# A change to a kernel

A Trainium2 kernel in raw Bass. Each change is traced through the code before it is run; then its result is given, and at the end why.

## The inputs

From the reference program:

~~~python
D_MODEL = 1024
BATCH = 1
SEQ = 256
DEPTH = 2
CHUNK = 64
N_META = 16
BLOCK = 128
N_MIXERS = 3
HEAD_DIM = 64
N_HEADS = D_MODEL // HEAD_DIM
N_KV_HEADS = 4
KV_GROUP = N_HEADS // N_KV_HEADS
KV_DIM = N_KV_HEADS * HEAD_DIM
WINDOW = 128
WINDOW_CHUNKS = WINDOW // CHUNK
ROPE_THETA = 10000.0
D_LRU = D_MODEL
LRU_BLOCK = 256
N_LRU_BLOCKS = D_LRU // LRU_BLOCK
CONV_WIDTH = 4
LRU_C = 8.0
D_FF = 2816
RMS_EPS = 1e-6
N_SB = len(range(0, DEPTH, N_MIXERS))
N_SWA = len(range(1, DEPTH, N_MIXERS))
N_LRU = len(range(2, DEPTH, N_MIXERS))
kernel_name = "hybrid_chunk_causal_sb_swa_rglru_macaron"
_drawn_inputs = setup_inputs
def setup_inputs(seed: int = 0) -> dict:
    key = jax.random.key(seed)
    ks = jax.random.split(key, 20)
    def nrm(k, shape, fan_in):
        return jax.random.normal(k, shape, jnp.float32) * fan_in ** -0.5
    u = jax.random.uniform(ks[18], (N_LRU, D_LRU), jnp.float32, minval=0.9, maxval=0.999)
    a_base = u ** (1.0 / LRU_C)
    lru_lambda = jnp.log(a_base) - jnp.log1p(-a_base)
    return {
        "x": jax.random.normal(ks[0], (BATCH, SEQ, D_MODEL), jnp.float32),
        "meta_tokens": jax.random.normal(ks[1], (N_META, D_MODEL), jnp.float32),
        "norm_g": 1.0 + 0.05 * jax.random.normal(ks[2], (DEPTH, 6, D_MODEL), jnp.float32),
        "ffn_w_gate": nrm(ks[3], (DEPTH, 2, D_MODEL, D_FF), D_MODEL),
        "ffn_w_up": nrm(ks[4], (DEPTH, 2, D_MODEL, D_FF), D_MODEL),
        "ffn_w_down": nrm(ks[5], (DEPTH, 2, D_FF, D_MODEL), D_FF),
        "sb_w_in": nrm(ks[6], (N_SB, D_MODEL, 3 * D_MODEL), D_MODEL),
        "sb_w_out": nrm(ks[7], (N_SB, D_MODEL, D_MODEL), D_MODEL),
        "swa_w_in": nrm(ks[8], (N_SWA, D_MODEL, D_MODEL + 2 * KV_DIM), D_MODEL),
        "swa_sinks": 0.5 * jax.random.normal(ks[9], (N_SWA, N_HEADS), jnp.float32),
        "swa_w_out": nrm(ks[10], (N_SWA, D_MODEL, D_MODEL), D_MODEL),
        "lru_w_in": nrm(ks[11], (N_LRU, D_MODEL, 2 * D_LRU), D_MODEL),
        "lru_conv_w": nrm(ks[12], (N_LRU, CONV_WIDTH, D_LRU), CONV_WIDTH),
        "lru_conv_b": 0.01 * jax.random.normal(ks[13], (N_LRU, D_LRU), jnp.float32),
        "lru_w_a": nrm(ks[14], (N_LRU, N_LRU_BLOCKS, LRU_BLOCK, LRU_BLOCK), LRU_BLOCK),
        "lru_b_a": 0.01 * jax.random.normal(ks[15], (N_LRU, D_LRU), jnp.float32),
        "lru_w_x": nrm(ks[16], (N_LRU, N_LRU_BLOCKS, LRU_BLOCK, LRU_BLOCK), LRU_BLOCK),
        "lru_b_x": 0.01 * jax.random.normal(ks[17], (N_LRU, D_LRU), jnp.float32),
        "lru_lambda": lru_lambda,
        "lru_w_out": nrm(ks[19], (N_LRU, D_LRU, D_MODEL), D_LRU),
    }
def setup_inputs(seed=0):
    import zlib
    import numpy as np
    out = dict(_drawn_inputs(seed))
    spreads = {}
    factors = {'swa_sinks': 8.0}
    for name, (base, spread) in spreads.items():
        noise = np.random.default_rng([zlib.crc32(name.encode()), seed]).standard_normal(out[name].shape)
        drawn = base * np.exp(spread * noise) if base else spread * noise
        out[name] = __import__('jax').numpy.asarray(drawn.astype(out[name].dtype))
    for name, factor in factors.items():
        out[name] = (out[name] * factor).astype(out[name].dtype)
    return out
~~~

## The kernel

This version passes the check below. Parts that the changes do not touch are left out, as marked.

~~~python
from contextlib import ExitStack
import numpy as np
import concourse.bass as bass
from concourse import mybir
P = 128
D = 1024
KT = D // P
SEQ = 256
META = 16
L = META + SEQ
DEPTH = 2
FF = 2816
HD = 64
NH = D // HD
# ... lines 15 to 21 left out
PW = 2048
RAW_SLOTS = 2
SLOTS = 4
HALF = PW // 2
SB_KEY = [0, 128, L - P]
SB_Q0 = [0, 128, 256]
SB_COL = [16, 288, 0]
SB_W = 432
SB_PAD = P - 16
SW_TOKENS = [list(range(144)), list(range(META)) + list(range(80, L))]
SW_RUNS = [(0, 0, 144), (144, 0, META), (160, 80, 192)]
SW_KEYS = [len(t) for t in SW_TOKENS]
SW_COL = [0, 144]
SW_W = 352
SW_WIN = [(0, 0, 0), (0, 16, 112), (1, 0, 0), (1, 80, 48)]
SWA_PANELS = [4, 0, 1, 2, 3, 5]
SW_EXP, SW_LAG = 5, 8
CONST = {}
_at = 0
for _n, _w in (("ident", P), ("ones", P), ("mask_sb", SB_W), ("tri", P), ("mask_sw", SW_W),
               ("rot", P), ("cos", L), ("sin", L)):
    CONST[_n] = (_at, _at + _w)
    _at += _w
CONST_W = _at
FEW = 2 * P
F32 = mybir.dt.float32
F32R = mybir.dt.float32r
ALU = mybir.AluOpType
ACT = mybir.ActivationFunctionType
AX = mybir.AxisListType
class Sub:
    def __init__(self, u, kind, g0, n_in, n_out, t_in, t_out):
        self.u, self.kind, self.g0, self.n_in, self.n_out = u, kind, g0, n_in, n_out
        self.layer, self.part = u // 3, u % 3
        self.pre = (self.layer * 6 + 2 * self.part) * KT
        self.post = self.pre + KT
        self.t_in, self.t_out = t_in, t_out
        self.factor = 1.0 if self.part == 1 else 0.5
        self.g_out = g0 + n_in
        self.end = g0 + n_in + n_out
def plan():
    subs, g = [], 0
    for u, (kind, n_in, n_out) in enumerate([("ffn", 22, 11), ("sb", 12, 4), ("ffn", 22, 11),
                                             ("ffn", 22, 11), ("swa", 6, 4), ("ffn", 22, 11)]):
        subs.append(Sub(u, kind, g, n_in, n_out, META if u == 5 else 0, META if u >= 4 else 0))
        g += n_in + n_out
    return subs, g
SUBS, PANELS = plan()
BANK_IN = [(0, 1), (2, 3), (4, 5), (6, 7)]
BANK_OUT = [4, 5, 6, 7, 0, 1, 2, 3]
BANK_POST, BANK_PRE = 6, 7
ROT_BANK = [4, 6, 4, 6, 4]
# ... lines 74 to 81 stand in the diff
            return ctx.enter_context(nc.sbuf_tensor(name, shape, dt))
        def sem(name):
            return ctx.enter_context(nc.semaphore(name))
        ps = ctx.enter_context(nc.psum_tensor("ps", [P, 8, 512], F32))
        const = sb("const", [P, CONST_W])
        raw = sb("raw", [P, RAW_SLOTS, PW])
        w_hi = sb("w_hi", [P, SLOTS, PW], F32R)
        w_lo = sb("w_lo", [P, SLOTS, PW], F32R)
        xT = sb("xT", [P, KT, L])
        y_hi = sb("y_hi", [P, KT, L], F32R)
        y_lo = sb("y_lo", [P, KT, L], F32R)
        fT = sb("fT", [P, KT, L])
        sq = sb("sq", [P, KT, L])
        gains = sb("gains", [P, DEPTH * 6 * KT])
        sinks = sb("sinks", [P, NH])
        rms_inv = sb("rms_inv", [P, L])
        pre_ms = sb("pre_ms", [P, L])
        pre_ln = sb("pre_ln", [P, L])
        eps_ms = sb("eps_ms", [P, L])
# ... lines 101 to 108 stand in the diff
            h_hi = ffn_sb("h_hi", [P, FF // P, L], F32R)
            h_lo = ffn_sb("h_lo", [P, FF // P, L], F32R)
            act = ffn_sb("act", [P, 2, 2, L])
            hid = ffn_sb("hid", [P, 2, 2, L])
        with ExitStack() as over:
            def mix_sb(name, shape, dt=F32):
                return over.enter_context(nc.sbuf_tensor(name, shape, dt))
            qkv = mix_sb("qkv", [P, 3 * KT, L])
            v_tok = mix_sb("v_tok", [P, 3, D])
# ... lines 118 to 137 left out
            inv = swa_sb("inv", [P, 2, 2, GROUP])
        def cst(name, rows=P, a=0, b=None):
            lo, hi = CONST[name]
# ... lines 141 to 161 stand in the diff
        hh_ready = sem("hh_ready")
        hl_ready = sem("hl_ready")
        f_done = sem("f_done")
# ... lines 165 to 173 left out
        x_ready = sem("x_ready")
# ... lines 175 to 210 left out
        stat = sem("stat")
        den_ready = sem("den_ready")
        inv_ready = sem("inv_ready")
        snk_sum = sem("snk_sum")
        snk_exp = sem("snk_exp")
# ... lines 216 to 224 stand in the diff
        def steps(eng, n, body):
            if n >= 8:
                with eng.Fori(0, n // 4) as it:
                    for i in range(4):
                        body(i, it)
                rest = range(n // 4 * 4, n)
            else:
                rest = range(n)
            for i in rest:
                body(i, 0)
        def n_split(t):
            return min(t.n_out - 1, PANELS - t.g_out - SLOTS)
# ... lines 237 to 291 stand in the diff
            nc.gpsimd.memset(sp[:, :, 0:SB_PAD], 0.0).then_inc(pad_zero, 1)
            nc.gpsimd.memset(w[:, :, 0:SB_PAD], 0.0).then_inc(pad_zero, 1)
            pool.wait_ge(const_in_sem, 16)
            for b in range(5):
# ... lines 296 to 300 left out
                nc.gpsimd.tensor_tensor(rot_c[:], qkv[:, 2 * b:2 * b + 2, :],
                                        spread(cst("cos"), 2, 0), ALU.mult).then_inc(rc_ready, 1)
                if b == 2:
                    pool.wait_ge(proj_drained, drained_before[4] + 6)
                    pool.wait_ge(win_zero, 1)
                    for n, (c, k0, zero) in enumerate(SW_WIN):
                        tokens = SW_TOKENS[c][k0 + zero:k0 + P]
                        cut = [i for i in range(len(tokens)) if i == 0 or tokens[i] != tokens[i - 1] + 1] + [len(tokens)]
                        for i0, i1 in zip(cut, cut[1:]):
                            cp = nc.gpsimd.tensor_copy(v_win[:, :, n, zero + i0:zero + i1],
                                                       qkv[:, 10:12, tokens[i0]:tokens[i0] + i1 - i0])
                        cp.then_inc(win_ready, 1)
        @block.scalar
        def _(a):
# ... lines 315 to 334 stand in the diff
                    nc.scalar.activation(fT[:, 4 * c:4 * c + 4, t0:L], xT[:, 4 * c:4 * c + 4, t0:L],
                                         ACT.Square).then_inc(x_sq, 1)
                conv_hi(SUBS[b].g0 + 3)
                a.wait_ge(pre_var, b + 1)
                nc.scalar.activation(pre_ln[:, t0:L], pre_ms[:, t0:L], ACT.Ln).then_inc(pre_log, 1)
                a.wait_ge(pre_log, b + 1)
# ... lines 341 to 356 stand in the diff
                    base = pairs_before[t.u]
                    def in_step(i, it):
                        conv_hi(t.g0 + i + 4, it)
# ... lines 360 to 364 left out
                        else:
                            a.wait_ge(h_ready, base + j + 1 + 2 * it)
                            nc.scalar.copy(h_hi[:, bass.ds(2 * j + 4 * it, 2), t.t_in:L],
                                           hid[:, j % 2, :, t.t_in:L]).then_inc(hh_ready, 1)
                    steps(a, 22, in_step)
                elif t.kind == "sb":
# ... lines 371 to 373 left out
                    for n in range(0, 6, 2):
                        a.wait_ge(v_turned, n + 1)
                        nc.scalar.copy(v_tok[:, n // 2, 0:512], ps[:, 2 + n, :]).then_inc(v_saved_a, 1)
                    for st in range(NH + 5):
# ... lines 378 to 387 left out
                        if st >= 5 and (st - 5) % 2 == 1:
                            q = (st - 5) // 2
                            a.wait_ge(o_done, 2 * q + 2)
                            nc.scalar.copy(y_hi[:, q, :], ps[:, 4 + q % 2, 0:L]).then_inc(oh_ready, 1)
                    conv_hi(t.g_out + 3)
                else:
# ... lines 394 to 414 left out
                    def save_o(q):
                        a.wait_ge(o_done, NH + 2 * q + 2)
                        nc.scalar.copy(y_hi[:, q, META:L], ps[:, 6 + q % 2, 0:256]).then_inc(oh_ready, 1)
                    for st in range(NH + SW_LAG + 3):
                        h = st - SW_LAG
                        if 0 <= h < NH:
                            a.wait_ge(pt_done, h + 1)
                            if h >= 2:
                                a.wait_ge(o_done, NH + h - 1)
                            nc.scalar.copy(p_t[:, h % 2], ps[:, 4 + h % 2, :]).then_inc(pt_saved, 1)
# ... lines 425 to 440 left out
                def save_f(n):
                    b0 = BANK_OUT[2 * n]
                    nc.scalar.copy(fT[:, 2 * n:2 * n + 2, t0:L], ps[:, b0:b0 + 2, t0:L]).then_inc(f_saved, 1)
                for n in range(3):
                    a.wait_ge(f_done, KT * k + 2 * n + 2)
                    b0 = BANK_OUT[2 * n]
                    nc.scalar.activation(sq[:, 2 * n:2 * n + 2, t0:L], ps[:, b0:b0 + 2, t0:L], ACT.Square)\
# ... lines 448 to 450 left out
                for d in range(6, 8):
                    a.wait_ge(f_done, KT * k + d + 1)
                    nc.scalar.activation(sq[:, d, t0:L], ps[:, BANK_OUT[d], t0:L], ACT.Square).then_inc(f_sq, 1)
                save_f(2)
                a.wait_ge(post_sum, k + 1)
                nc.scalar.activation(post_ln[:, t0:L], ps[:, BANK_POST, t0:L], ACT.Ln,
                                     scale=t.factor ** -2 / D).then_inc(post_log, 1)
                a.wait_ge(post_log, k + 1)
# ... lines 459 to 468 stand in the diff
                if g >= PANELS:
                    return
                for c in range(2):
                    part = slice(c * HALF, (c + 1) * HALF)
                    v.wait_ge(hi_ready, 2 * g + c + 1 + 8 * it)
                    nc.vector.tensor_tensor(w_lo[:, g % SLOTS, part], raw[:, g % RAW_SLOTS, part],
                                            w_hi[:, g % SLOTS, part].bitcast(F32), ALU.subtract).then_inc(lo_ready, 1)
            def y_low(b, d):
                t0 = SUBS[b].t_in
                v.wait_ge(yh_ready, KT * b + d + 1)
                nc.vector.scalar_tensor_tensor(
                    out=y_lo[:, d, t0:L], in0=xT[:, d, t0:L],
                    scalar=gains[:, SUBS[b].pre + d:SUBS[b].pre + d + 1],
                    in1=y_hi[:, d, t0:L].bitcast(F32), op0=ALU.mult, op1=ALU.subtract).then_inc(yl_ready, 1)
            def pre_norm(b):
# ... lines 484 to 486 left out
                for n, m in enumerate((4, 2, 1)):
                    nc.vector.tensor_tensor(fT[:, 0:m, t0:L], fT[:, 0:m, t0:L], fT[:, m:2 * m, t0:L],
                                            ALU.add).then_inc(x_acc, 1)
                    v.wait_ge(x_acc, 3 * b + n + 1)
                conv_lo(t.g0 + 3)
                v.wait_ge(pre_sum, b + 1)
                nc.vector.tensor_scalar(pre_ms[:, t0:L], ps[:, BANK_PRE, t0:L], 1.0 / D, EPS,
                                        ALU.mult, ALU.add).then_inc(pre_var, 1)
                v.wait_ge(pre_var, b + 1)
                nc.vector.tensor_scalar(eps_ms[:, t0:L], pre_ms[:, t0:L], EPS, None, ALU.mult).then_inc(eps_ready, 1)
# ... lines 497 to 510 stand in the diff
            for t in SUBS:
                if t.kind == "ffn":
                    base = pairs_before[t.u]
                    t0 = t.t_in
                    def in_step(i, it):
                        j = i // 2
                        b0 = BANK_IN[i % 4][0]
                        v.wait_ge(panel_done, t.g0 + i + 1 + 4 * it)
# ... lines 519 to 534 left out
                else:
# ... lines 536 to 545 left out
                    def drain(i, it):
                        b0 = BANK_IN[i % 4][0]
                        v.wait_ge(panel_done, t.g0 + i + 1 + 4 * it)
                        nc.vector.tensor_tensor(qkv[:, bass.ds(2 * i + 8 * it, 2), :], ps[:, b0:b0 + 2, 0:L],
                                                spread(rms_inv, 2, 0), ALU.mult).then_inc(proj_drained, 1)
                        if t.kind == "swa" and i == 3:
                            v.wait_ge(const_in_sem, 16)
# ... lines 553 to 561 left out
                    steps(v, 8 if t.kind == "sb" else 0, drain)
                    for i in range(8 if t.kind == "sb" else 0, t.n_in):
                        drain(i, 0)
                if t.kind == "sb":
                    v.wait_ge(const_in_sem, 16)
# ... lines 567 to 605 left out
                elif t.kind == "swa":
                    v.wait_ge(const_in_sem, 16)
                    def mask_scores(h):
# ... lines 609 to 612 left out
                        nc.vector.scalar_tensor_tensor(out=s[:, gq % 3, h % GROUP], in0=ps[:, h % 4, 0:SW_W],
                                                       scalar=SCALE, in1=cst("mask_sw"), op0=ALU.mult,
                                                       op1=ALU.add).then_inc(s_ready, 1)
                    def maxima(gq, half):
                        q, hs = gq % 2, slice(2 * half, 2 * half + 2)
                        v.wait_ge(s_ready, GROUP * gq + 2 * half + 2)
                        for c in range(2):
                            nc.vector.tensor_reduce(top[:, q, c, hs],
                                                    s[:, gq % 3, hs, SW_COL[c]:SW_COL[c] + SW_KEYS[c]],
                                                    AX.X, ALU.max).then_inc(stat, 1)
                    def sink_maxima(gq):
                        q = gq % 2
                        v.wait_ge(stat, 5 * gq + 4)
                        sk = sinks[:, GROUP * gq:GROUP * gq + GROUP].unsqueeze(1).broadcast_to([P, 2, GROUP])
                        nc.vector.tensor_tensor(top[:, q], top[:, q], sk, ALU.max).then_inc(stat, 1)
                        v.wait_ge(stat, 5 * gq + 5)
                        nc.vector.tensor_scalar(neg[:, q], top[:, q], -1.0, None, ALU.mult).then_inc(top_ready, 1)
                        v.wait_ge(top_ready, gq + 1)
                        nc.vector.tensor_tensor(snk[:, q], neg[:, q], sk, ALU.add).then_inc(snk_sum, 1)
                    def normalise(gq, half):
                        q, hs = gq % 2, slice(2 * half, 2 * half + 2)
                        v.wait_ge(snk_exp, gq + 1)
                        v.wait_ge(p_exp, 8 * gq + 4 * half + 4)
                        nc.vector.tensor_tensor(den[:, q, :, hs], tot[:, q, :, hs], snk[:, q, :, hs], ALU.add)\
                            .then_inc(den_ready, 1)
                        v.wait_ge(den_ready, 2 * gq + half + 1)
                        nc.vector.reciprocal(inv[:, q, :, hs], den[:, q, :, hs]).then_inc(inv_ready, 1)
                        v.wait_ge(inv_ready, 2 * gq + half + 1)
# ... lines 641 to 645 left out
                    def save_o(q):
                        v.wait_ge(oh_ready, 8 + q + 1)
                        nc.vector.tensor_tensor(y_lo[:, q, META:L], ps[:, 6 + q % 2, 0:256],
                                                y_hi[:, q, META:L].bitcast(F32), ALU.subtract).then_inc(ol_ready, 1)
# ... lines 650 to 674 left out
                if t.kind == "ffn":
                    nc.vector.scalar_tensor_tensor(out=sq[:, 0, t0:L], in0=eps_ms[:, t0:L], scalar=float(KT),
                                                   in1=sq[:, 0, t0:L], op0=ALU.mult, op1=ALU.add).then_inc(f_acc, 1)
# ... lines 678 to 682 left out
                nc.vector.tensor_tensor(sq[:, 0:2, t0:L], sq[:, 0:2, t0:L], sq[:, 4:6, t0:L],
                                        ALU.add).then_inc(f_acc, 1)
                v.wait_ge(f_acc, 4 * k + 3)
                nc.vector.tensor_tensor(sq[:, 0, t0:L], sq[:, 0, t0:L], sq[:, 1, t0:L], ALU.add).then_inc(f_acc, 1)
                for d in range(6, 8):
                    v.wait_ge(f_sq, 5 * k + d - 2)
                    nc.vector.tensor_copy(fT[:, d, t0:L], ps[:, BANK_OUT[d], t0:L]).then_inc(f_saved2, 1)
                v.wait_ge(post_ready, k + 1)
                v.wait_ge(f_saved, 3 * k + 3)
                v.wait_ge(f_saved2, 2 * k + 2)
# ... lines 693 to 699 stand in the diff
                for d in range(KT):
                    if d > 0:
                        u_of(d + 1)
                    v.wait_ge(u_ready, KT * k + d + 1)
                    nc.vector.scalar_tensor_tensor(out=xT[:, d, t0:L], in0=scaled[:, d % 2, t0:L],
                                                   scalar=gains[:, t.post + d:t.post + d + 1],
                                                   in1=xT[:, d, t0:L], op0=ALU.mult,
                                                   op1=ALU.add).then_inc(x_ready, 1)
# ... lines 708 to 714 stand in the diff
                        u_of(1)
                    elif t.u < 5:
                        y_low(t.u + 1, d - 1)
# ... lines 718 to 727 stand in the diff
                pc = slice(col, col + P)
# ... lines 729 to 749 stand in the diff
                for k in range(KT):
                    if k == KT - 1 and t.u:
                        pe.wait_ge(x_acc, 3 * t.u + 3)
# ... lines 753 to 760 stand in the diff
                            if k in (0, 4):
                                pe.wait_ge(lo_ready, 2 * g + 1 + k // 4)
# ... lines 763 to 769 left out
                        pe.wait_ge(yl_ready, KT * t.u + k + 1)
# ... lines 771 to 776 left out
                    else:
                        pe.wait_ge(yl_ready, KT * t.u + k + 1)
                        for i in range(head):
                            g = t.g0 + i
                            for c in range(2):
                                mm = three(ps[:, BANK_IN[i][c], t0:L], g % SLOTS, 256 * k + P * c,
                                           y_hi[:, k, t0:L], y_lo[:, k, t0:L], False, True)
                            mm.then_inc(panel_done, 1)
                def in_panel(i, it):
                    g = t.g0 + i
                    pe.wait_ge(lo_ready, 2 * g + 2 + 8 * it)
# ... lines 788 to 796 left out
                    for c in range(2):
                        for k in range(KT):
                            mm = three(ps[:, BANK_IN[i % 4][c], t0:L], g % SLOTS, 256 * k + P * c,
                                       y_hi[:, k, t0:L], y_lo[:, k, t0:L], k == 0, k == KT - 1)
                    mm.then_inc(panel_done, 1)
                def rotate(b):
                    if b == 0:
                        pe.wait_ge(const_in_sem, 16)
# ... lines 805 to 807 left out
                    for c in range(2):
                        mm = nc.tensor.matmul(ps[:, ROT_BANK[b] + c, 0:L], cst("rot"), qkv[:, 2 * b + c, :],
                                              start=True, stop=True)
                    mm.then_inc(rot_done, 1)
# ... lines 812 to 817 stand in the diff
                in_panel(3, 0)
                if t.kind == "swa":
# ... lines 820 to 824 left out
                else:
                    steps(pe, t.n_in - 4, lambda i, it: in_panel(i + 4, it))
                if t.kind == "sb":
                    qd = drained_before[t.u]
                    def scores(h):
# ... lines 830 to 832 left out
                        for n in (2, 0, 1):
                            k0, width = SB_KEY[n], max(L - SB_Q0[n], P)
                            queries = qkv[r, h // 2:h // 2 + 2, :].rearrange("p a t -> p (a t)")
                            mm = nc.tensor.matmul(ps[:, h % 2, SB_COL[n]:SB_COL[n] + width],
                                                  qkv[r, KT + h // 2, k0:k0 + P],
                                                  queries[:, SB_Q0[n]:SB_Q0[n] + width], start=True, stop=True)
                        mm.then_inc(z_done, 1)
                    def running_sums(h):
# ... lines 841 to 846 left out
                        for n, m in ((2, 2), (0, 0), (0, 1), (0, 2), (1, 1), (1, 2)):
                            at, src = SB_COL[n] + SB_Q0[m] - SB_Q0[n], SB_PAD + SB_COL[m]
                            back = SB_PAD if m == 2 and n < 2 else 0
                            width = max(L - SB_Q0[m], P) - back
                            mm = nc.tensor.matmul(ps[:, 2 + h % 2, at - back:at + width],
# ... lines 852 to 854 left out
                        mm.then_inc(c_done, 1)
                    def values(h):
# ... lines 857 to 864 left out
                        for n in range(3):
                            back = SB_PAD if n == 2 else 0
                            src = SB_PAD + SB_COL[n]
                            mm = nc.tensor.matmul(ps[r, 4 + q % 2, SB_Q0[n] - back:L],
# ... lines 869 to 871 left out
                        mm.then_inc(o_done, 1)
                    pe.wait_ge(const_in_sem, 16)
# ... lines 874 to 877 left out
                    for n in range(6):
                        for c in range(4):
                            mm = nc.tensor.transpose(
                                ps[:, 2 + n, P * c:P * c + P],
                                qkv[:, 2 * KT + 4 * (n % 2) + c, SB_KEY[n // 2]:SB_KEY[n // 2] + P], cst("ident"))
                        mm.then_inc(v_turned, 1)
# ... lines 884 to 890 left out
                elif t.kind == "swa":
                    def scores(h):
# ... lines 893 to 899 left out
                        for c in range(2):
                            mm = nc.tensor.matmul(ps[:, h % 4, SW_COL[c]:SW_COL[c] + SW_KEYS[c]],
                                                  qkv[r, 2 + h // 2, META + P * c:META + P * c + P],
                                                  kd[r, kv, SW_COL[c]:SW_COL[c] + SW_KEYS[c]], start=True, stop=True)
                        mm.then_inc(s_done, 1)
                    def turn(h):
# ... lines 906 to 911 left out
                        for n, (c, k0, _) in enumerate(SW_WIN):
                            mm = nc.tensor.transpose(ps[:, 4 + h % 2, P * n:P * n + P],
                                                     pr[:, SW_COL[c] + k0:SW_COL[c] + k0 + P], cst("ident"))
                        mm.then_inc(pt_done, 1)
                    def values(h):
# ... lines 917 to 924 left out
                        for n, (c, _, zero) in enumerate(SW_WIN):
                            mm = nc.tensor.matmul(ps[r, 6 + q % 2, P * c:P * c + P], vt[:, n, vc],
                                                  p_t[:, h % 2, P * n:P * n + P], start=(zero == 0),
                                                  stop=(zero > 0))
                        mm.then_inc(o_done, 1)
                    def turn_v():
                        pe.wait_ge(win_ready, 4)
                        pe.wait_ge(rs_ready, 4)
                        for n in range(4):
                            for c in range(2):
                                at = 256 * (n % 2) + P * c
                                mm = nc.tensor.transpose(ps[:, 6 + n // 2, at:at + P], v_win[:, c, n, :], cst("ident"))
                            if n % 2:
                                mm.then_inc(v_turned, 1)
# ... lines 939 to 952 left out
                def out_panel(i, it, first=False, last=False):
                    g = t.g_out + i
                    pe.wait_ge(lo_ready, 2 * g + 2 + 8 * it)
                    if t.kind == "ffn":
                        pe.wait_ge(hl_ready, pairs_before[t.u] + i + 1 + 4 * it)
                    elif first:
                        pe.wait_ge(ol_ready, 8 if t.kind == "sb" else 16)
                    for d in range(KT):
                        if first and t.kind == "ffn" and d % 2 == 0:
                            pe.wait_ge((gate_ready, h_ready)[d // 2 % 2], pairs_before[t.u] + 10 + d // 4)
                        for c in range(2):
                            mm = three(ps[:, BANK_OUT[d], t0:L], g % SLOTS, D * c + P * d,
                                       src_hi[:, 2 * i + c + 8 * it, t0:L], src_lo[:, 2 * i + c + 8 * it, t0:L],
                                       first and c == 0, last and c == 1)
                        if last:
                            mm.then_inc(f_done, 1)
                    if last:
                        post_sums()
                    else:
                        mm.then_inc(panel_done, 1)
                def post_sums():
                    pe.wait_ge(f_saved, 3 * t.u + 2)
                    for d in (6, 7, 0):
# ... lines 976 to 979 left out
                        mm = nc.tensor.matmul(ps[:, BANK_POST, t0:L], cst("ones"), sq[:, d, t0:L],
                                              start=(d == 6), stop=(d == 0))
                        if d == 6:
                            mm.then_inc(panel_done, 1)
                    mm.then_inc(post_sum, 1)
# ... lines 985 to 1000 stand in the diff
        lo, hi = CONST[name]
        return c[:, lo:hi]
    p = np.arange(P)
    for n in range(3):
        q = np.arange(SB_Q0[n], L)
        key = SB_KEY[n] + p
        seen = (key[:, None] < q[None, :]) & (key[:, None] >= (256 if n == 2 else 0))
        part("mask_sb")[:, SB_COL[n]:SB_COL[n] + len(q)] = np.where(seen, 0, HIDDEN)
    part("tri")[:] = p[:, None] >= p[None, :]
    part("ident")[:] = np.eye(P)
    part("ones")[:] = 1
    for n in range(2):
        key = np.array(SW_TOKENS[n])
        key_chunk = np.where(key < META, -1, (key - META) // CHUNK)
        own = (2 * n + p // CHUNK)[:, None]
        seen = (key_chunk == -1) | ((key_chunk >= own - 1) & (key_chunk <= own))
        part("mask_sw")[:, SW_COL[n]:SW_COL[n] + len(key)] = np.where(seen, 0, HIDDEN)
    first = p % HD < HD // 2
    part("rot")[np.where(first, p + HD // 2, p - HD // 2), p] = np.where(first, -1, 1)
    freq = np.float32(THETA) ** (-np.arange(HD // 2, dtype=np.float32) / np.float32(HD // 2))
    angle = np.arange(L, dtype=np.float32)[None, :] * freq[p % (HD // 2)][:, None]
# ... lines 1022 to 1043 stand in the diff
~~~

## The check

Each version is built for the chip and then run in the instruction-level simulator with its race detector on. The run must end, and the outputs must be finite and agree with the reference within bounds. A version can fail by a data race, a semaphore race, a deadlock, NaN or inf, wrong values, a read of memory that it has not written, or a refusal by the build. The simulator fills memory that was never written with NaN and refuses most reads of bytes that still belong to an earlier tile. The race detector takes semaphore waits and drains, with what follows from them, as order. Queue order serves between TensorE's matmuls and transposes, except in the row-tile case below; on another engine it does not order a compute instruction's write after an earlier compute instruction's read, whatever the distance. It also counts as data races, when nothing orders them, two engines on one PSUM bank and 32-partition quadrant, reads included; two matmuls from different row tiles of one tiling mode into one bank and quadrant; and two Pool instructions in which different Q7 cores both read or both write the same 16 partitions, the cores being counted from each operand's start partition. A wait on an engine's compute instruction covers its earlier compute instructions. Most reads of SBUF or PSUM bytes last written under another tensor's name are refused, padding included.

## Change 1, to the kernel above

~~~diff
--- before.py
+++ after.py
@@ -74,8 +74,7 @@
 ROPE_AT = {4: 3, 6: 4}
 OUT_PARTS = [(0, 0), (1, 0), (0, 1), (1, 1)]
 HEAD = 3
-def build(nc, x_in, meta_in, norm_g, w_gate, w_up, w_down, sb_w_in, sb_w_out,
-          swa_w_in, swa_sinks, swa_w_out, const_in, out):
+def build(nc, x_in, gains_in, sinks_in, panels_in, const_in, out):
     ctx = ExitStack()
     with ctx:
         def sb(name, shape, dt=F32):
@@ -101,8 +100,6 @@
         post_ln = sb("post_ln", [P, L])
         post_f = sb("post_f", [P, L])
         scaled = sb("scaled", [P, 2, L])
-        g_rows = sb("g_rows", [DEPTH * 6 * KT, P])
-        s_row = sb("s_row", [1, NH])
         with ExitStack() as over:
             def ffn_sb(name, shape, dt=F32):
                 return over.enter_context(nc.sbuf_tensor(name, shape, dt))
@@ -141,21 +138,15 @@
             return const[0:rows, lo + a:(hi if b is None else lo + b)]
         def spread(ap, n, t0):
             return ap[:, t0:L].unsqueeze(1).broadcast_to([P, n, L - t0])
-        def x_rows(t):
-            return t[:].rearrange("p a b -> p (a b)")[:, 0:2 * D].rearrange("p (a n) -> p a n", a=2)
-        def meta_rows(t):
-            return t[0:META].rearrange("p a b -> p (a b)")[:, 0:D]
-        few_landed = sem("few_landed")
         const_in_sem = sem("const_landed")
-        x_landed = sem("x_landed")
+        x_landed = [sem(f"x_landed{i}") for i in range(2)]
+        first_landed = sem("first_landed")
         small_landed = sem("small_landed")
+        sinks_landed = sem("sinks_landed")
         raw_landed = [sem(f"raw_landed{i}") for i in range(RAW_SLOTS)]
         hi_ready = sem("hi_ready")
         lo_ready = sem("lo_ready")
         panel_done = sem("panel_done")
-        small_T = sem("small_T")
-        small_ready = sem("small_ready")
-        x_turned = sem("x_turned")
         gate_ready = sem("gate_ready")
         silu_ready = sem("silu_ready")
         h_ready = sem("h_ready")
@@ -216,9 +207,6 @@
         p_ready = sem("p_ready")
         pt_done = sem("pt_done")
         pt_saved = sem("pt_saved")
-        out_turned = sem("out_turned")
-        out_a = sem("out_a")
-        out_d = sem("out_d")
         out_stored = sem("out_stored")
         pairs_before = [11 * sum(1 for t in SUBS[:u] if t.kind == "ffn") for u in range(7)]
         drained_before = [sum(t.n_in for t in SUBS[:u] if t.kind != "ffn") for u in range(7)]
@@ -237,55 +225,24 @@
         block = ctx.enter_context(nc.Block())
         @block.sync
         def _(sp_eng):
-            sp_eng.dma_start(x_rows(sq), x_in.rearrange("(a p) d -> p a d", p=P)).then_inc(x_landed, 16)
-            def load(g, more, src):
-                if g >= RAW_SLOTS:
-                    sp_eng.wait_ge(lo_ready, 2 * (g - RAW_SLOTS + 1) + 2 * more)
-                sp_eng.dma_start(raw[:, g % RAW_SLOTS, :].rearrange("p (k n) -> p k n", n=src.shape[-1]), src)\
-                      .then_inc(raw_landed[g % RAW_SLOTS], 16)
-            def columns(wt, i):
-                return wt.rearrange("(k p) n -> p k n", p=P)[:, :, bass.ds(256 * i, 256)]
-            def rows(wt, i):
-                return wt.rearrange("(r c p) n -> p r c n", c=2, p=P)[:, bass.ds(i, 1)].rearrange(
-                    "p r c n -> p (r c) n")
-            def pairs(lo, n, body):
-                with sp_eng.Fori(0, n // 2) as it:
-                    for c in range(2):
-                        body(lo + c, 2 * it, 2 * it + c)
-                if n % 2:
-                    body(lo + n - 1, 0, n - 1)
-            for t in SUBS:
-                if t.kind == "ffn":
-                    j = t.part // 2
-                    if t.u == 0:
-                        load(0, 0, columns(w_gate[0, 0], 0))
-                        sp_eng.wait_ge(small_landed, 32)
-                        load(1, 0, columns(w_up[0, 0], 0))
-                        with sp_eng.Fori(1, 11) as it:
-                            load(2, 2 * it - 2, columns(w_gate[0, 0], it))
-                            load(3, 2 * it - 2, columns(w_up[0, 0], it))
-                    else:
-                        with sp_eng.Fori(0, 11) as it:
-                            load(t.g0, 2 * it, columns(w_gate[t.layer, j], it))
-                            load(t.g0 + 1, 2 * it, columns(w_up[t.layer, j], it))
-                    pairs(t.g_out, 11, lambda g, more, i: load(g, more, rows(w_down[t.layer, j], i)))
-                else:
-                    w_in, w_out = (sb_w_in[0], sb_w_out[0]) if t.kind == "sb" else (swa_w_in[0], swa_w_out[0])
-                    if t.kind == "sb":
-                        pairs(t.g0, t.n_in, lambda g, more, i: load(g, more, columns(w_in, i)))
-                    else:
-                        for i in range(t.n_in):
-                            load(t.g0 + i, 0, columns(w_in, SWA_PANELS[i]))
-                    pairs(t.g_out, t.n_out, lambda g, more, i: load(g, more, rows(w_out, i)))
-            out_v = out.rearrange("(a p) d -> a p d", p=P)
-            for n, (a, half) in enumerate(OUT_PARTS):
-                if n < 3:
-                    sp_eng.wait_ge(out_a, n + 1)
-                else:
-                    sp_eng.wait_ge(out_d, 1)
-                sp_eng.dma_start(out_v[a, :, 512 * half:512 * half + 512],
-                                 x_rows(sq)[:, a, 512 * half:512 * half + 512]).then_inc(out_stored, 16)
-            sp_eng.wait_ge(out_stored, 64)
+            def panel(g):
+                return panels_in[g:g + 1].rearrange("g p n -> (g p) n")
+            sp_eng.dma_start(raw[:, 0, 0:HALF], panel(0)[:, 0:HALF]).then_inc(first_landed, 16)
+            sp_eng.dma_start(xT[:, 0:4, :], x_in[:, 0:4, :]).then_inc(x_landed[0], 16)
+            sp_eng.dma_start(raw[:, 0, HALF:PW], panel(0)[:, HALF:PW]).then_inc(raw_landed[0], 16)
+            sp_eng.dma_start(xT[:, 4:KT, :], x_in[:, 4:KT, :]).then_inc(x_landed[1], 16)
+            sp_eng.dma_start(raw[:, 1, :], panel(1)).then_inc(raw_landed[1], 16)
+            def load(g, it):
+                sp_eng.wait_ge(lo_ready, 2 * (g - RAW_SLOTS + 1) + 4 * it)
+                src = panels_in[bass.ds(2 * it + g, 1)].rearrange("g p n -> (g p) n")
+                sp_eng.dma_start(raw[:, g % RAW_SLOTS, :], src).then_inc(raw_landed[g % RAW_SLOTS], 16)
+            with sp_eng.Fori(0, PANELS // 2 - 1) as it:
+                for c in range(2):
+                    load(2 + c, it)
+            for d in range(KT):
+                sp_eng.wait_ge(x_ready, KT * 5 + d + 1)
+                sp_eng.dma_start(out[:, d, :], xT[:, d, META:L]).then_inc(out_stored, 16)
+            sp_eng.wait_ge(out_stored, 16 * KT)
         @block.gpsimd
         def _(pool):
             pool.wait_ge(proj_drained, 1)
@@ -315,20 +272,25 @@
             def conv_hi(g, it=0):
                 if g >= PANELS:
                     return
-                a.wait_ge(raw_landed[g % RAW_SLOTS], 16 * (g // RAW_SLOTS + 1) + 32 * it)
+                if g >= 1:
+                    a.wait_ge(raw_landed[g % RAW_SLOTS], 16 * (g // RAW_SLOTS + 1) + 32 * it)
                 if g >= SLOTS:
                     a.wait_ge(panel_done, g - SLOTS + 1 + 4 * it)
                 for c in range(2):
+                    if g == 0 and c == 1:
+                        a.wait_ge(raw_landed[0], 16)
                     part = slice(c * HALF, (c + 1) * HALF)
                     nc.scalar.copy(w_hi[:, g % SLOTS, part], raw[:, g % RAW_SLOTS, part]).then_inc(hi_ready, 1)
             def split_y(b):
                 t0 = SUBS[b].t_in
                 for d in range(0 if b == 0 else 1, KT):
-                    a.wait_ge(x_ready, KT * b + d + 1)
+                    if b == 0:
+                        a.wait_ge(x_landed[d // 4], 16)
+                    else:
+                        a.wait_ge(x_ready, KT * (b - 1) + d + 1)
                     nc.scalar.activation(y_hi[:, d, t0:L], xT[:, d, t0:L], ACT.Copy,
                                          scale=gains[:, SUBS[b].pre + d:SUBS[b].pre + d + 1]).then_inc(yh_ready, 1)
                 if b == 0:
-                    a.dma_start(const[:, FEW:CONST_W], const_in[:, FEW:CONST_W]).then_inc(const_in_sem, 16)
                     conv_hi(1)
                     conv_hi(2)
                 for c in range(2):
@@ -341,16 +303,13 @@
                 nc.scalar.activation(rms_inv[:, t0:L], pre_ln[:, t0:L], ACT.Exp, scale=-0.5).then_inc(rms_ready, 1)
                 if SUBS[b].kind == "ffn":
                     nc.scalar.preload_act_table_set("silu_and_others")
-            a.dma_start(const[:, 0:FEW], const_in[:, 0:FEW]).then_inc(few_landed, 16)
-            a.dma_start(meta_rows(fT), meta_in).then_inc(x_landed, 16)
-            a.dma_start(g_rows[:], norm_g.rearrange("l n (k p) -> (l n k) p", p=P)).then_inc(small_landed, 16)
-            a.dma_start(s_row[:], swa_sinks).then_inc(small_landed, 16)
+            a.dma_start(gains[:], gains_in).then_inc(small_landed, 16)
+            a.dma_start(const[:], const_in).then_inc(const_in_sem, 16)
+            a.dma_start(sinks[:], sinks_in).then_inc(sinks_landed, 16)
             nc.scalar.preload_act_table_set("natural_log_exp_and_others")
+            a.wait_ge(first_landed, 16)
             conv_hi(0)
-            a.wait_ge(small_T, 1)
-            nc.scalar.copy(gains[:], ps[:, 7, 288:288 + 96]).then_inc(small_ready, 1)
-            nc.scalar.copy(sinks[:], ps[:, 7, 384:384 + NH]).then_inc(small_ready, 1)
-            a.wait_ge(small_ready, 2)
+            a.wait_ge(small_landed, 16)
             split_y(0)
             for t in SUBS:
                 if t.kind == "ffn":
@@ -459,10 +418,6 @@
                 nc.scalar.activation(post_f[:, t0:L], post_ln[:, t0:L], ACT.Exp, scale=-0.5).then_inc(post_ready, 1)
                 if t.u < 5:
                     split_y(t.u + 1)
-                else:
-                    for n, (c, half) in enumerate(OUT_PARTS[:3]):
-                        a.wait_ge(out_turned, n + 1)
-                        nc.scalar.copy(x_rows(sq)[:, c, 512 * half:512 * half + 512], ps[:, n, :]).then_inc(out_a, 1)
         @block.vector
         def _(v):
             def conv_lo(g, it=0):
@@ -497,14 +452,10 @@
                 v.wait_ge(eps_ready, b + 1)
                 v.wait_ge(rms_ready, b + 1)
             conv_lo(0)
+            v.wait_ge(small_landed, 16)
             for d in range(KT):
-                v.wait_ge(x_turned, d + 1)
-                nc.vector.tensor_copy(xT[:, d, :], ps[:, d, 0:L]).then_inc(x_ready, 1)
-                if d == 0:
-                    v.wait_ge(small_ready, 2)
-                else:
-                    y_low(0, d - 1)
-            y_low(0, KT - 1)
+                v.wait_ge(x_landed[d // 4], 16)
+                y_low(0, d)
             conv_lo(1)
             conv_lo(2)
             pre_norm(0)
@@ -693,7 +644,7 @@
                 def u_of(d):
                     if d < KT:
                         if d >= 2:
-                            v.wait_ge(x_ready, KT * (k + 1) + d - 1)
+                            v.wait_ge(x_ready, KT * k + d - 1)
                         nc.vector.tensor_tensor(scaled[:, d % 2, t0:L], fT[:, d, t0:L], post_f[:, t0:L],
                                                 ALU.mult).then_inc(u_ready, 1)
                 u_of(0)
@@ -708,7 +659,7 @@
                     if d == 0:
                         if t.u < 5:
                             b = t.u + 1
-                            v.wait_ge(x_ready, KT * b + 1)
+                            v.wait_ge(x_ready, KT * (b - 1) + 1)
                             nc.vector.tensor_scalar(y_hi[:, 0, SUBS[b].t_in:L], xT[:, 0, SUBS[b].t_in:L],
                                                     gains[:, SUBS[b].pre:SUBS[b].pre + 1], None,
                                                     ALU.mult).then_inc(yh_ready, 1)
@@ -718,10 +669,6 @@
                 if t.u < 5:
                     y_low(t.u + 1, KT - 1)
                     pre_norm(t.u + 1)
-                else:
-                    c, half = OUT_PARTS[3]
-                    v.wait_ge(out_turned, 4)
-                    nc.vector.tensor_copy(x_rows(sq)[:, c, 512 * half:512 * half + 512], ps[:, 3, :]).then_inc(out_d, 1)
         @block.tensor
         def _(pe):
             def three(dst, slot, col, yh, yl, first, last):
@@ -729,21 +676,6 @@
                 nc.tensor.matmul(dst, w_lo[:, slot, pc], yh, start=first, stop=False)
                 nc.tensor.matmul(dst, w_hi[:, slot, pc], yh, start=False, stop=False)
                 return nc.tensor.matmul(dst, w_hi[:, slot, pc], yl, start=False, stop=last)
-            pe.wait_ge(few_landed, 16)
-            pe.wait_ge(x_landed, 32)
-            for d in range(KT):
-                if d == 2:
-                    pe.wait_ge(small_landed, 32)
-                    nc.tensor.transpose(ps[:, 7, 288:288 + 96], g_rows[:], cst("ident", 96, 0, 96))
-                    nc.tensor.matmul(ps[:, 7, 384:384 + NH], cst("ones", 1), s_row[:], start=True, stop=True)\
-                        .then_inc(small_T, 1)
-                if d == 7:
-                    pe.wait_ge(small_ready, 2)
-                nc.tensor.transpose(ps[:, d, 0:META], meta_rows(fT)[:, P * d:P * d + P], cst("ident", META, 0, META))
-                for c in range(2):
-                    mm = nc.tensor.transpose(ps[:, d, META + P * c:META + P * c + P],
-                                             x_rows(sq)[:, c, P * d:P * d + P], cst("ident"))
-                mm.then_inc(x_turned, 1)
             for t in SUBS:
                 t0 = t.t_in
                 head = HEAD if t.u else 1
@@ -753,8 +685,6 @@
                         nc.tensor.matmul(ps[:, BANK_PRE, t0:L], cst("ones"), fT[:, 0, t0:L],
                                          start=True, stop=True).then_inc(pre_sum, 1)
                     pe.wait_ge(yh_ready, KT * t.u + k + 1)
-                    if t.u == 0 and k == 0:
-                        pe.wait_ge(x_ready, 2)
                     if k < KT - 1:
                         for i in range(head):
                             g = t.g0 + i
@@ -812,6 +742,7 @@
                 for i in range(head, 3):
                     in_panel(i, 0)
                 if t.u == 0:
+                    pe.wait_ge(const_in_sem, 16)
                     pe.wait_ge(x_acc, 3)
                     nc.tensor.matmul(ps[:, BANK_PRE, t0:L], cst("ones"), fT[:, 0, t0:L],
                                      start=True, stop=True).then_inc(pre_sum, 1)
@@ -985,16 +916,6 @@
                 out_panel(0, 0, first=True)
                 steps(pe, t.n_out - 2, lambda i, it: out_panel(i + 1, it))
                 out_panel(t.n_out - 1, 0, last=True)
-            for d in range(KT):
-                pe.wait_ge(x_ready, KT * 6 + d + 1)
-                for n, (a, half) in enumerate(OUT_PARTS):
-                    if half == d // 4:
-                        mm = nc.tensor.transpose(ps[:, n, P * (d % 4):P * (d % 4) + P],
-                                                 xT[:, d, META + P * a:META + P * a + P], cst("ident"))
-                        if d % 4 == 3:
-                            mm.then_inc(out_turned, 1)
-_INS = ["x", "meta_tokens", "norm_g", "ffn_w_gate", "ffn_w_up", "ffn_w_down", "sb_w_in", "sb_w_out",
-        "swa_w_in", "swa_sinks", "swa_w_out"]
 def constants():
     c = np.zeros((P, CONST_W), np.float32)
     def part(name):
@@ -1022,22 +943,45 @@
     part("cos")[:] = np.cos(angle)
     part("sin")[:] = np.sin(angle)
     return c
+def columns(wt):
+    k, n = wt.shape
+    return wt.reshape(k // P, P, n // 256, 256).transpose(2, 1, 0, 3).reshape(n // 256, P, PW)
+def rows(wt):
+    k, n = wt.shape
+    return wt.reshape(k // 256, 2, P, n).transpose(0, 2, 1, 3).reshape(k // 256, P, PW)
+def panels(inputs):
+    parts = []
+    for t in SUBS:
+        if t.kind == "ffn":
+            j = t.part // 2
+            gate, up = columns(inputs["ffn_w_gate"][t.layer, j]), columns(inputs["ffn_w_up"][t.layer, j])
+            parts.append(np.stack([gate, up], axis=1).reshape(2 * len(gate), P, PW))
+            parts.append(rows(inputs["ffn_w_down"][t.layer, j]))
+        elif t.kind == "sb":
+            parts += [columns(inputs["sb_w_in"][0]), rows(inputs["sb_w_out"][0])]
+        else:
+            parts += [columns(inputs["swa_w_in"][0])[SWA_PANELS], rows(inputs["swa_w_out"][0])]
+    return np.ascontiguousarray(np.concatenate(parts))
 def kernel(**inputs):
     import numpy as _np
     import concourse.bacc as _bacc
     from concourse import mybir as _mybir
     from concourse.bass_utils import run_bass_kernel_spmd as _run
     nc = _bacc.Bacc("TRN2", target_bir_lowering=False, num_devices=1)
+    given = {name: _np.asarray(a) for name, a in inputs.items()}
+    tokens = _np.concatenate([given["meta_tokens"], given["x"][0]])
+    laid = {
+        "x": _np.ascontiguousarray(tokens.T.reshape(KT, P, L).transpose(1, 0, 2)),
+        "gains": _np.ascontiguousarray(given["norm_g"].reshape(DEPTH * 6 * KT, P).T),
+        "sinks": _np.ascontiguousarray(_np.broadcast_to(given["swa_sinks"], (P, NH))),
+        "panels": panels(given),
+        "const": constants(),
+    }
     arrays, args = {}, []
-    for name in _INS:
-        a = _np.ascontiguousarray(inputs[name])
+    for name, a in laid.items():
         arrays[f"in_{name}_dram"] = a
         args.append(nc.dram_tensor(f"in_{name}_dram", a.shape, _mybir.dt.from_np(a.dtype), kind="ExternalInput").ap())
-    c = constants()
-    arrays["const_dram"] = c
-    args.append(nc.dram_tensor("const_dram", c.shape, F32, kind="ExternalInput").ap())
-    args.append(nc.dram_tensor("out_0_dram", (1, SEQ, D), F32, kind="ExternalOutput").ap())
-    x, *rest, out = args
-    build(nc, x.rearrange("b s d -> (b s) d"), *rest, out.rearrange("b s d -> (b s) d"))
+    args.append(nc.dram_tensor("out_0_dram", (P, KT, SEQ), F32, kind="ExternalOutput").ap())
+    build(nc, *args)
     r = _run(nc, [arrays], core_ids=[0])
-    return r.results[0]["out_0_dram"]
+    return _np.ascontiguousarray(r.results[0]["out_0_dram"].transpose(2, 1, 0).reshape(1, SEQ, D))
~~~

### Trace

1. The hunks in order.
- `build` signature: new operands `gains_in`, `sinks_in`, `panels_in`; host-laid `x_in`.
- SBUF tensors `g_rows` and `s_row` go.
- Semaphores: `few_landed`, `small_T`, `small_ready`, `x_turned` go; `x_landed` becomes a pair; `first_landed` and `sinks_landed` are new; `out_turned`, `out_a`, `out_d` go.
- Sync queue: panel loads from one DRAM array, `xT` in two halves, output stored from `xT` directly.
- ScalarE: `conv_hi` and `split_y` waits; DMAs of `gains`, `const`, `sinks`; the PSUM copies into `gains` and `sinks` go.
- VectorE: the start no longer drains `xT` from PSUM; `x_ready` is renumbered by minus 8; the last output copy goes.
- TensorE: input and output transposes go; a `const_in_sem` wait is added before the first norm sum.
- Host: `columns`, `rows`, `panels`, the `laid` arrays and the output transpose.

2. Panel loading. `plan()` gives four FFNs of 33 panels, 16 for sb and 10 for swa, so `PANELS` = 158. The loop `Fori(0, PANELS // 2 - 1)` runs 78 trips over g = 2 + 2·it and 3 + 2·it. The first trip loads 2 and 3, trip 40 loads 82 and 83, and the last (77) loads 156 and 157. The wait for g = 2 is `lo_ready` ≥ 2·1 + 4·it: 2 at first, which means both halves of panel 0 are split; at it = 40 it is 162 = 2·81, so panel 80 is done. Slots and parity agree. `conv_lo` waits on `hi_ready`, so a `lo_ready` value also covers ScalarE's read of `raw`. No overwrite is early.

3. Does the split load of panel 0 miscount? Half 0 increments `first_landed`, half 1 increments `raw_landed[0]` to 16. ScalarE runs `a.wait_ge(first_landed, 16)` and then `conv_hi(0)`, which waits `raw_landed[0]` ≥ 16 before c = 1. Panel 2 makes it 32, and `conv_hi(2)` waits 16·(1 + 1) = 32. Panel 1 uses `raw_landed[1]` at 16. Panel 2's DMA is issued only after `lo_ready` ≥ 2, hence after half 1 was awaited, so the two increments never mix. Closed.

4. Host layouts. `columns` yields [n/256, 128, 8·256], matching the column `256 * k + P * c`. `rows` yields [k/256, 128, 2·1024], matching `D * c + P * d`. Gate and up are interleaved by `np.stack(..., axis=1)`, as panels 2j and 2j + 1. `SWA_PANELS` has six entries for six panels. `gains` is [96, 128] transposed to [128, 96], indexed by (layer·6 + n)·8 + k, which matches `pre` and `post`. `x` is [128, 8, 272] with the 16 meta tokens first. `sinks` is [1, 16] broadcast to [128, 16], the shape of the SBUF tensor. All are float32 and all agree.

5. Start of `xT` and `gains`. ScalarE waits `small_landed` ≥ 16 and `x_landed[d // 4]` ≥ 16 before each `y_hi`. VectorE waits `small_landed` and the same `x_landed` before `y_low(0, d)`, which also waits `yh_ready`. The `Square` reads of `xT` follow ScalarE's waits on both halves. Later readers of `gains` are on these two engines. Every printed read is covered.

6. TensorE at the start. `pe.wait_ge(x_ready, 2)` guarded the drains of PSUM banks 0 and 1. Those drains are gone, together with the transposes that filled the banks, so the wait has nothing left to protect. The first matmul waits `yh_ready` and, at k = 0, `lo_ready`. `cst("ones")` is first read in the unit-0 norm sum, now after `pe.wait_ge(const_in_sem, 16)`. The one `const` DMA covers all columns, so later TensorE uses of ident and ones follow that same wait. ScalarE issues the DMA before its first wait, so nothing blocks it.

7. `x_ready` numbering. Increments now come only from the residual update, 8 per unit, 48 in all. In unit k, `u_of(d)` waits 8k + d − 1. For d = 2, called in iteration 1, the value 8k + 1 is reached by the d = 0 update. At d = 7 it waits 8k + 6, reached by update 5, which was the reader of `scaled` slot 1. The y_hi write for unit b waits 8(b − 1) + 1, and `split_y(b)` waits 8(b − 1) + d + 1, up to 8b. All are reachable; there is no deadlock on printed lines.

8. Output. Sync waits `x_ready` ≥ 40 + d + 1, from 41 to 48, then stores `xT[:, d, META:L]`, shape [128, 256], into `out[:, d, :]`, the same shape. Unit 5 has `t_out` = 16 and updates exactly those columns; `xT` is not written afterwards. The final wait is 16·8 = 128, the sum of eight DMAs. The host transposes (2, 1, 0) to [256, 8, 128], so the feature is d·128 + p. Right.

9. `sinks`. The old writer was `nc.scalar.copy(sinks[:], ps[:, 7, 384:384 + NH])`, with ScalarE waiting `small_ready` ≥ 2. The new writer is `a.dma_start(sinks[:], sinks_in).then_inc(sinks_landed, 16)`. The printed reader is VectorE's `sink_maxima`: `sk = sinks[:, GROUP * gq:...]`, used in the `ALU.max` and again in `snk`. Which wait orders the DMA before that read? `sinks_landed` appears in the diff twice, at its declaration and at this increment. The name did not exist before, so no line left out and unchanged can wait on it.

10. Could another wait supply the order? `sink_maxima` waits `stat`, whose increments come from reductions of `s`; `s` comes from score matmuls and `mask_sw`. The swa branch waits `const_in_sem` ≥ 16, but that belongs to the DMA issued before `sinks` on the ScalarE queue. The Trainium skill's DMA page says that DMAs through the same engine or queue are not ordered and that the completion semaphore is the ordering available; a wait on an earlier DMA says nothing about a later one. `small_landed` belongs to the `gains` DMA, earlier still. After `sinks`, ScalarE issues no printed DMA; sync's transfers have their own semaphores. ScalarE's later compute shows only that the DMA was issued, not that it landed.

11. Does elapsed time help? The read is in unit 4, long after the start, so the 8 KiB will in practice have landed and the values would be right. The detector, however, takes semaphore waits and drains as order, not distance in time. The DMA's write of `sinks` and VectorE's first read at gq = 0 are unordered on every schedule. That is a data race.

12. Weighing. Counts, layouts, slots and the renumbered semaphore all close on the printed lines. The single fault is the unawaited `sinks` load, certain on every schedule. NaN or wrong values are improbable, because the transfer finishes early; no deadlock comes from a semaphore that nobody awaits. The forecast is a data race between the `sinks` DMA and VectorE's maximum in the swa unit.

Verdict before the run: it fails with a data race (chance of passing: 4 in 100).

### Result

The version failed with a data race.

~~~text
RaceCondition: Single-core race (core 0)
READ(sinks) without proper synchronization with prior op WRITE(sinks) that updates sinks_landed to 16, but this READ only waited on sinks_landed >= 0. The prior op is SDMA packets on HWDGE queue of Activation (qActDynamicHW) engines 0,1,2,3,4,5,6,7,8,9,10,11,12,13,14,15 (#2 on engine 0).
Prior Instruction I-137 : ACT DMACopy out=[dt.float32@sinks_set:[[16, 128], [1, 16]]] in=[dt.float32@in_sinks_dram_set:[[16, 128], [1, 16]]] queue=qActDynamicHW mode=Copy oob_is_err=True cce_op=AluOpType.bypass single_packet=False ant_dge_precooked=True  update:S[sinks_landed]+=16
Current Instruction I-2480 : DVE TensorTensor wait:S[stat]>=4 out=[dt.float32@top_set:[[16, 128], [1, 8]]] in=[dt.float32@top_set:[[16, 128], [1, 8]], dt.float32@sinks_set:[[16, 128], [0, 2], [1, 4]]] op=AluOpType.max  update:S[stat]++1
~~~

## Trying a fix

Steps 9 and 10 found this fault: `sinks_landed` reaches 16 through the DMA I-137, yet the DVE `ALU.max` I-2480 waits only `stat` ≥ 4, hence `sinks_landed` ≥ 0. VectorE needs one full-count wait; at the head of its swa branch it precedes both printed uses of `sk`.

~~~diff
--- before.py
+++ after.py
@@ -557,4 +557,5 @@
                 elif t.kind == "swa":
                     v.wait_ge(const_in_sem, 16)
+                    v.wait_ge(sinks_landed, 16)
                     def mask_scores(h):
                         gq = h // GROUP
~~~

The wait runs on VectorE before every `sink_maxima`, so both reads of `sinks` follow the landed DMA. One DMA raises the semaphore to 16, and ScalarE issues it before its first wait, so no deadlock and no further increment can arise. No SBUF space is added. What remains is a fault after I-2480, in the rest of unit 4, unit 5 or the stores of `xT`; their printed counts close, so the risk is small. Chance of passing: 94 in 100.

The patched version passed the check.

The pass confirms that one wait at the head of VectorE's swa branch orders both printed reads of `sinks` after the DMA and adds no deadlock; the patched version was not run on a chip. The patch cures the fault. The wait stands earlier than the reads need, since `maxima` reads no `sinks`. It keeps the whole change.

## Why change 1 failed

The deciding rule is in the DMA page of the Trainium skill: only the full completion count shows that the data landed. In the kernel before, ScalarE wrote `sinks` by `nc.scalar.copy(...)` with an increment of `small_ready`, and VectorE waited `small_ready` at 2 near its start, which covered its later reads. Both went with the change.

On a chip the order is equally absent. The DMA is issued at the start and the read is in unit 4, so stale data is unlikely in practice (not run), but nothing guarantees it.

The trace in hindsight. The forecast was right for the right cause; steps 9 and 10 decided it and hold in what they conclude. Recounted: 158 panels, 78 trips, `lo_ready` 162 at trip 40, `x_ready` 41 to 48 and 128 for `out_stored` all hold; 128 partitions of 16 floats are 8 KiB. One phrase in step 10 is too narrow: it traces the increments of `stat` to reductions of `s`, but the maximum in `sink_maxima` increments `stat` too. The four increments before the first read come from the reductions in `maxima`, so the conclusion stands. The result bears out step 11: distance in time gave no order. The patched version keeps the loads, stores and renumbered `x_ready` and passes, which supports steps 2 to 8 together, none of them tested alone. Step 7 limited itself to printed lines.

To carry over. When a tensor's on-chip writer is replaced by a DMA with a new semaphore, look for a full-count wait on that semaphore that is ordered before each engine's first read, either on the reading engine or on another engine whose later signal it awaits; a wait on an earlier DMA of the same queue does not cover it.
